# A change to a kernel

A Trainium2 kernel in Tile. Each change is traced through the code before it is run; then its result is given, and at the end why.

## The inputs

From the reference program:

~~~python
D_MODEL = 1024
BATCH = 1
SEQ = 512
DEPTH = 1
DEC_BATCH = 1
DEC_SEQ = 2048
PAST_LEN = 128
HEAD_DIM = 64
N_Q_HEADS = 8
N_KV_HEADS = 2
GQA_GROUP = N_Q_HEADS // N_KV_HEADS
D_ATTN = N_Q_HEADS * HEAD_DIM
D_KV = N_KV_HEADS * HEAD_DIM
WINDOW = 128
BLOCK = 128
POOL_WINDOWS = (2, 4, 8, 16)
N_POOL_GROUPS = len(POOL_WINDOWS)
D_POOL = 256
POOL_GROUP_DIM = D_POOL // N_POOL_GROUPS
D_HYENA = 256
HYENA_ORDER = 2
FILTER_BANDS = 16
FILTER_EMB = 1 + 2 * FILTER_BANDS
FILTER_HIDDEN = 64
N_FILTERS = 2 * HYENA_ORDER
DECAY_FAST_PCT = 0.3
DECAY_SLOW_PCT = 1.5
DECAY_TARGET = 1e-2
SHORT_CONV = 3
D_IN_PROJ = D_ATTN + 2 * D_KV + D_POOL + (HYENA_ORDER + 1) * D_HYENA
D_CAT = D_ATTN + D_POOL + D_HYENA
D_FF = 2816
FFN_CONV = 3
EPS = 1e-6
NEG_INF = -1e30
kernel_name = "hymba_style_bidir_hybrid_encoder"
~~~

The reference program's inputs, by name, type and shape:

~~~text
x_prompt: float32 [1, 512, 1024]
x_sample: float32 [1, 2048, 1024]
norm1_g: float32 [1, 1024]
w_in: float32 [1, 1024, 1792]
q_norm_g: float32 [1, 64]
k_norm_g: float32 [1, 64]
attn_sink: float32 [1, 8]
pool_w: float32 [1, 4, 64, 64]
pool_scale: float32 [1, 256]
hy_conv_w: float32 [1, 3, 768]
hy_conv_b: float32 [1, 768]
filt_w1: float32 [1, 33, 64]
filt_b1: float32 [1, 64]
filt_freq1: float32 [1, 64]
filt_w2: float32 [1, 64, 64]
filt_b2: float32 [1, 64]
filt_freq2: float32 [1, 64]
filt_w3: float32 [1, 64, 1024]
hy_bias: float32 [1, 2, 256]
out_norm_g: float32 [1, 1024]
w_out: float32 [1, 1024, 1024]
norm2_g: float32 [1, 1024]
w_ffn_in: float32 [1, 1024, 5632]
ffn_conv_w: float32 [1, 3, 5632]
ffn_conv_b: float32 [1, 5632]
w_ffn_out: float32 [1, 2816, 1024]
~~~

## The kernel

This version passes the check below. Parts that the changes do not touch are left out, as marked.

~~~python
from contextlib import ExitStack
import itertools
import math
import numpy as np
import concourse.bass as bass
import concourse.tile as tile
from concourse import mybir
from concourse._compat import with_exitstack
F32 = mybir.dt.float32
F32R = mybir.dt.float32r
AF = mybir.ActivationFunctionType
ALU = mybir.AluOpType
PSUM = bass.MemoryType.PSUM
DRAM = bass.MemoryType.DRAM
DM = 1024
KD = DM // 128
# ... lines 17 to 19 left out
EPS = 1e-6
# ... lines 21 to 29 left out
        self.L = L
# ... lines 31 to 36 left out
        self.NB = L // 128
SEQS = {"s": Seq("s", 2048), "p": Seq("p", 512)}
# ... lines 39 to 44 left out
    k1 = np.arange(32, dtype=f8)
# ... lines 46 to 55 left out
    for nm, qs in (("s1a", (0, 2)), ("s1b", (1, 3))):
# ... lines 57 to 71 left out
    for nm, qs in (("i1a", (0, 2)), ("i1b", (1, 3))):
# ... lines 73 to 92 left out
        L, N2, J, R, G, Cp = s.L, s.N2, s.J, s.R, s.G, s.Cp
# ... lines 94 to 165 left out
def _arrays(inputs):
# ... lines 167 to 170 left out
    p = {k: t[k] for k, _ in CONST + MCONST if k in t}
    p["go"], p["fcb"] = cols(x["out_norm_g"][0]), cols(x["ffn_conv_b"][0])
# ... lines 173 to 179 left out
    for h in range(2):
        r = slice(64 * h, 64 * h + 64)
        p["w1"][33 * h:33 * h + 33, r] = x["filt_w1"][0]
        p["w2"][r, r] = x["filt_w2"][0]
    for g in range(4):
        r = slice(64 * (g % 2), 64 * (g % 2) + 64)
        p["poolw"][r, g // 2 * 128 + r.start:g // 2 * 128 + r.stop] = x["pool_w"][0, g]
    p["hyb"][0] = x["hy_bias"][0].reshape(-1)
    two = [np.stack([x[k][0] for k in ks], 1) for ks in (("filt_freq1", "filt_b1", "filt_freq2", "filt_b2"), ("q_norm_g", "k_norm_g", "q_norm_g"))]
    p["fb"], p["qk"] = (np.concatenate([v, v], 0) for v in two)
    p["sink"] = np.broadcast_to(x["attn_sink"][0], (128, 8))
    out = {k: x[k] for k in DIRECT}
    for nm, lay in (("cst", CONST), ("mcst", MCONST)):
        out[nm] = np.ascontiguousarray(np.concatenate([p[k].reshape(128, n) for k, n in lay], 1))
    out.update({k: t[k] for k in TABLES})
    return out
RATIO = 1.2
# ... lines 197 to 204 stand in the diff
class Trunk:
    def __init__(self, ctx, tc, d):
        self.ctx, self.tc, self.nc, self.d = ctx, tc, tc.nc, d
        self.dr = ctx.enter_context(tc.tile_pool(name="dr", bufs=1, space=DRAM, reuse_waits="tile"))
        self.qkv, self.pT, self.kd, self.cat, self.x2, self.act = {}, {}, {}, {}, {}, {}
        for s in SEQS.values():
            n = s.name
            self.qkv[n] = self.dr.tile([s.L, 768], F32, name="qkv" + n)
            self.pT[n] = self.dr.tile([DM, s.L], F32, name="pT" + n)
            self.kd[n] = self.dr.tile([2, 128, 32, s.Cp], F32, name="kd" + n)
            self.cat[n] = self.dr.tile([DM, s.L], F32, name="cat" + n)
            self.x2[n] = self.dr.tile([s.L, DM], F32, name="x2" + n)
            self.act[n] = self.dr.tile([D_FF, s.L], F32, name="act" + n)
    def consts(self, c):
        nc, d = self.nc, self.d
        t = c.tile([128, sum(n for _, n in CONST)], F32, name="cst")
        def ident_load():
            nc.scalar.dma_start(out=t[:, :128], in_=d["cst"][:, :128])
            nc.scalar.dma_start(out=t[:, 128:], in_=d["cst"][:, 128:])
        self.ident_load = ident_load
        self.views(t, CONST)
        self.fcw = self.fcw.rearrange("p (i k) -> p i k", i=3)
        self.mhalf = c.tile([128, 8], F32, name="mhalf")
        nc.vector.memset(self.mhalf, -0.5)
        self.one = c.tile([128, 1], F32, name="one")
        nc.vector.memset(self.one, 1.0)
# ... lines 231 to 248 left out
    def bank(self, i):
        return self.ps.tile([128, 512], F32, tag=f"b{i}", name=f"b{i}")
    def rotate(self, ids):
        it = itertools.cycle(ids)
        return lambda: self.bank(next(it))
    def need(self, key):
        while key not in self.done:
            yield None
    def until(self, t):
        while self.now < t:
            yield None
# ... lines 260 to 262 left out
    def split(self, x, hi, lo):
        nc = self.nc
        self.keep(nc.scalar.activation(hi, x, AF.Copy))
        self.keep(nc.vector.tensor_tensor(lo, x, hi, op=ALU.subtract))
    def mm3(self, ps, lhi, llo, rhi, rlo, start, stop):
        nc = self.nc
        nc.tensor.matmul(ps, lhsT=lhi, rhs=rhi, start=start, stop=False)
        nc.tensor.matmul(ps, lhsT=lhi, rhs=rlo, start=False, stop=False)
        nc.tensor.matmul(ps, lhsT=llo, rhs=rhi, start=False, stop=stop)
    def row(self, pool, src, name):
        t = pool.tile([128, DM], F32, bufs=1, name=name)
        self.nc.sync.dma_start(out=t, in_=src.rearrange("(o f) -> o f", o=1).to_broadcast([128, DM]))
        return t
    def norm_load(self, pool, src, n, bufs):
        x = pool.tile([128, DM], F32, tag="nx", bufs=bufs, name="nx")
        self.nc.sync.dma_start(out=x[:n], in_=src)
        return x
    def norm(self, pool, g, x, n):
        nc = self.nc
        sq = pool.tile([128, DM], F32, tag="nsq", bufs=1, name="nsq")
        ss = pool.tile([128, 1], F32, tag="ss", bufs=3, name="ss")
        self.keep(nc.scalar.activation(sq[:n], x[:n], AF.Square, accum_out=ss[:n]))
        self.keep(nc.vector.tensor_scalar(ss[:n], ss[:n], 1.0 / DM, EPS, op0=ALU.mult, op1=ALU.add))
        r = pool.tile([128, 1], F32, tag="rr", bufs=3, name="rr")
        self.keep(nc.gpsimd.tensor_tensor(r[:n], ss[:n], self.mhalf[:n, 0:1], op=ALU.pow))
        self.keep(nc.vector.scalar_tensor_tensor(x[:n], x[:n], r[:n], g[:n], op0=ALU.mult, op1=ALU.mult))
        return x
    def norm_t(self, xn, n, hi, lo, c0, bank):
        nc = self.nc
        for k0 in range(0, KD, 4):
            ps = bank()
            for i in range(4):
                k = k0 + i
                nc.tensor.transpose(ps[:, i * 128:i * 128 + n], xn[:n, 128 * k:128 * k + 128], self.ident[:n, :n])
            pv = ps.rearrange("p (k t) -> p k t", k=4)[:, :, :n]
# ... lines 298 to 445 stand in the diff
        q = pool.tile([128, 512], F32, tag="q", bufs=1, name="q")
        nc.vector.tensor_scalar(q, x, 1.0 / TWO_PI, MAGIC, op0=ALU.mult, op1=ALU.add)
        nc.vector.tensor_scalar(q, q, MAGIC, None, op0=ALU.subtract)
        for cc in (PI_C1, PI_C2, PI_C3):
            nc.vector.scalar_tensor_tensor(x, q, -cc, x, op0=ALU.mult, op1=ALU.add)
        nc.vector.tensor_scalar(x, x, PI_LIM, -PI_LIM, op0=ALU.min, op1=ALU.max)
    def spectra(self, s, a):
        nc, tc, d = self.nc, self.tc, self.d
        J, G, n = s.J, s.G, s.name
        if "fb" not in self.done:
            self.done.add("fb")
            tc.keep_in_program_order(nc.vector.tensor_tensor(self.fb[:, :, 1], self.fb[:, :, 1], self.fb[:, :, 0], op=ALU.mult))
        with tc.tile_pool(name="spec" + n, bufs=2, side="right", reuse_waits="tile") as pool:
# ... lines 459 to 461 left out
            def first(i):
# ... lines 463 to 482 left out
            for i in range(s.L // 512 + 1):
                nxt = None
                if i < s.L // 512:
                    nxt = first(i)
# ... lines 487 to 544 left out
    def hyena(self, s, jobs, a):
# ... lines 546 to 548 left out
        n, L, R, G, J = s.name, s.L, s.R, s.G, s.J
        C = 128 * len(jobs[0]) // G
# ... lines 551 to 553 left out
        with tc.tile_pool(name="hy" + n, bufs=2, side="right", reuse_waits="tile") as pool:
# ... lines 555 to 603 left out
                    kb = pool.tile([128, nb, C], F32, tag="kb", name="kb")
# ... lines 605 to 714 left out
        n, L = s.name, s.L
# ... lines 716 to 736 left out
                def add(o, x, y):
                    nc.vector.tensor_tensor(o, x, y, op=ALU.add)
# ... lines 739 to 762 left out
        sq = pool.tile([128, 8, 64], F32, tag="sq", bufs=1, name="sq")
        nc.scalar.activation(sq[:, :nh], x, AF.Square)
        ss = pool.tile([128, 8], F32, tag="hss", bufs=2, name="hss")
# ... lines 766 to 770 left out
    def attention(self, s, qb, tb, ob_):
        nc, tc, d = self.nc, self.tc, self.d
        n, L, NB = s.name, s.L, s.NB
        qkv = self.qkv[n].rearrange("(b p) f -> p b f", p=128)
# ... lines 775 to 780 left out
        with tc.tile_pool(name="at" + n, bufs=2, side="right", reuse_waits="tile") as pool:
# ... lines 782 to 849 left out
            def scores(kv, blk, b, ctx):
# ... lines 851 to 854 left out
                k0, k1 = max(0, blk - 1), min(NB, blk + 2)
                nk = (k1 - k0) * 128
# ... lines 857 to 872 left out
                ng = pool.tile([128, 4], F32, tag="ng", name="ng")
                nc.vector.tensor_scalar(ng, mx, -1.0, None, op0=ALU.mult)
                es = pool.tile([128, 4], F32, tag="es", name="es")
                nc.vector.tensor_tensor(es, sk, mx, op=ALU.subtract)
                nc.scalar.activation(es, es, AF.Exp)
                den = pool.tile([128, 4], F32, tag="den", name="den")
                for h in range(4):
                    nc.scalar.activation(sc[h][:, :nk], sc[h][:, :nk], AF.Exp, bias=ng[:, h:h + 1],
                                         accum_out=den[:, h:h + 1])
                nc.vector.tensor_tensor(den, den, es, op=ALU.add)
                nc.vector.reciprocal(den, den)
                for h in range(4):
                    if h < 2:
                        nc.scalar.activation(sc[h][:, :nk], sc[h][:, :nk], AF.Copy, scale=den[:, h:h + 1])
                    else:
                        nc.vector.tensor_scalar(sc[h][:, :nk], sc[h][:, :nk], den[:, h:h + 1], None, op0=ALU.mult)
                for i in range(k1 - k0):
                    todo.append((kv, blk, sc, vv[:, k0 + i - w0, :], i, k1 - k0, self.now + T_SM))
            def product(po, phi, plo, v, i, nkb, kv, blk):
                nc.tensor.matmul(po, lhsT=v, rhs=phi, start=(i == 0), stop=False)
                nc.tensor.matmul(po, lhsT=v, rhs=plo, start=False, stop=(i == nkb - 1))
                if i == nkb - 1:
                    ob = pool.tile([64, 512], F32, tag="ob", name="ob")
                    nc.scalar.activation(ob, po[64:128], AF.Copy)
                    nc.vector.tensor_tensor(ob, po[0:64], ob, op=ALU.add)
# ... lines 898 to 903 stand in the diff
                    yield from self.until(t)
                    ps = tb()
                    for h in range(4):
                        nc.tensor.transpose(ps[:, h * 128:h * 128 + 128], sc[h][:, i * 128:i * 128 + 128], self.ident)
                    phi = pool.tile([128, 512], F32R, tag="phi", name="phi")
                    plo = pool.tile([128, 512], F32R, tag="plo", name="plo")
                    nc.scalar.activation(phi, ps, AF.Copy)
                    nc.vector.tensor_tensor(plo, ps, phi, op=ALU.subtract)
                    if open_:
                        t, args = open_.pop()
                        yield 430
                        yield from self.until(t)
# ... lines 916 to 918 left out
                    open_.append((self.now + T_PT, (self.po, phi, plo, v, i, nkb, kv, blk)))
                    yield 430
            todo, open_ = [], []
            units = [(kv, c, half) for c in range(nch) for kv in range(2) for half in range(2)]
            ctx = yield from prep(*units[0])
            for u, (kv, c, half) in enumerate(units):
                box = []
                def ahead():
                    box.append((yield from prep(*units[u + 1])))
                nxt = ahead() if u + 1 < len(units) else iter(())
                for b in range(2):
                    for cost in itertools.chain(scores(kv, 4 * c + 2 * half + b, b, ctx), outputs(6)):
                        yield cost
                        c2 = next(nxt, None)
                        if c2:
                            yield c2
                yield from nxt
                if box:
# ... lines 937 to 1021 stand in the diff
        with self.tc.tile_pool(name=f"ffp{n}{h0}", bufs=2, side=side, reuse_waits="tile") as pool:
            g2 = self.row(pool, self.d["norm2_g"][0], "g2")
            t, last = h0, None
            while t < h1 or last:
# ... lines 1026 to 1038 stand in the diff
        n, L = s.name, s.L
        hi, lo = hs
        for f in range(NF):
            cvs = []
            for part in range(2):
                m = part * NF + f
                w = pool.tile([128, KD, 128], F32, tag="fw", bufs=2, name="fw")
                nc.sync.dma_start(out=w, in_=d["w_ffn_in"][0, :, m * 128:m * 128 + 128].rearrange("(k p) f -> p k f", p=128))
                whi = pool.tile([128, KD, 128], F32R, tag="fwhi", bufs=3, name="fwhi")
                wlo = pool.tile([128, KD, 128], F32R, tag="fwlo", bufs=3, name="fwlo")
                self.split(w, whi, wlo)
                cv = cvp.tile([128, 1024], F32, tag="cv", bufs=3, name="cv")[:, :T]
                for a, b, c0, c1 in cuts:
                    ps = bank()
                    for k in range(KD):
                        self.mm3(ps[:, :c1 - c0], whi[:, k], wlo[:, k], hi[:, k, c0 - h0:c1 - h0], lo[:, k, c0 - h0:c1 - h0],
                                 k == 0, k == KD - 1)
                        if k < KD - 1:
                            yield 650 * (c1 - c0) / 512
                    nc.scalar.activation(cv[:, a - t0:b - t0], ps[:, a - c0:b - c0], AF.Identity, scale=self.fcw[:, 1, m:m + 1],
                                         bias=self.fcb[:, m:m + 1])
                    for tap in (0, 2):
                        x, y = max(a, 1 - tap), min(b, L + 1 - tap)
                        o = cv[:, x - t0:y - t0]
                        nc.vector.scalar_tensor_tensor(o, ps[:, x + tap - 1 - c0:y + tap - 1 - c0], self.fcw[:, tap, m:m + 1], o,
                                                       op0=ALU.mult, op1=ALU.add)
# ... lines 1065 to 1070 left out
    def wo_load(self, dst, f, raw):
        for h in range(2):
            hs = slice(h * 512, h * 512 + 512)
# ... lines 1074 to 1076 left out
        self.wo[f] = (dst[:, 0], dst[:, 1])
    def act_split(self, pool, raw, tag, bufs):
        hi = pool.tile([128, 512], F32R, tag=tag + "h", bufs=bufs, name=tag + "h")
        lo = pool.tile([128, 512], F32R, tag=tag + "l", bufs=bufs, name=tag + "l")
# ... lines 1081 to 1086 left out
        nc.vector.tensor_tensor(x, ps, x, op=ALU.add)
        nc.sync.dma_start(out=self.d["y_" + n][0, r0:r0 + 128, hs], in_=x)
    def ffn_out(self, units, pool):
        nc, d = self.nc, self.d
        order = []
# ... lines 1092 to 1096 left out
        for u, f0 in order:
# ... lines 1098 to 1104 left out
            for i in range(2):
                whi, wlo = self.wo[f0 + i]
                for t in range(2):
                    ts = slice(i * 256 + t * 128, i * 256 + t * 128 + 128)
                    for h in range(2):
                        hh = slice(h * 512, h * 512 + 512)
# ... lines 1111 to 1115 left out
    def drive(self, main, side, ratio):
        debt = 0.0
        for c in main:
            if c is None:
                c = next(side, -1) if side is not None else None
                if c == -1:
                    side = c = None
                self.now += 200 if c is None else c
                continue
            self.now += c
            debt += c * ratio
            while side is not None and debt > 0:
                c = next(side, -1)
                if c is None:
                    debt = min(debt, CAP)
                    break
                if c < 0:
                    side = None
                else:
                    self.now += c
                    debt -= c + 50
        return side
    def weave(self, x, y):
        for c in x:
            yield c
            c = next(y, None)
            if c:
                yield c
        yield from y
    def mark(self, *key):
        self.done.add(key)
        return
        yield
    def run(self):
        tc, nc, d = self.tc, self.nc, self.d
        S, P = SEQS["s"], SEQS["p"]
        self.done, self.now, self.strict = set(), 0.0, False
        chain = itertools.chain
        c = self.ctx.enter_context(tc.tile_pool(name="const", bufs=1, reuse_waits="tile"))
        self.ps = self.ctx.enter_context(tc.tile_pool(name="ps", bufs=1, space=PSUM, reuse_waits="tile"))
        self.consts(c)
        def pooled(s, a):
            with tc.tile_pool(name="pool" + s.name, bufs=2, side="right", reuse_waits="tile") as pool:
                yield from self.pooling(s, a, pool)
        def big(pool):
# ... lines 1161 to 1171 stand in the diff
            return sets["up" in self.done][0]()
        def att(i):
            return lambda: sets["up" in self.done][1][i]()
        att = [att(i) for i in range(3)]
        big_ = {}
# ... lines 1177 to 1201 stand in the diff
        wctx = ExitStack()
        pool = wctx.enter_context(tc.tile_pool(name="ffw", bufs=1, reuse_waits="tile"))
        cvp = wctx.enter_context(tc.tile_pool(name="cv", bufs=1, reuse_waits="tile"))
        side = self.drive(self.ffn_in(S, pool, cvp, hA, 0, 0, 1024, cuts[0], fb), side, RATIO_P)
        self.drive(side or (), None, 0)
        hB = hview(big(pa))
        prep = self.drive(self.ffn_in(P, pool, cvp, hp, 0, 0, 512, ((0, 512, 0, 512),), fb),
                          self.ffn_prep(S, "right", hB, 1022, 2048, a), 0.1)
        self.drive(prep or (), None, 0)
        hctx.close()
        pb = self.ctx.enter_context(tc.tile_pool(name="pb", bufs=1, side="right", reuse_waits="tile"))
        po = self.ctx.enter_context(tc.tile_pool(name="ffo", bufs=1, side="right", reuse_waits="tile"))
        self.wo = {}
        def wviews(t):
            t = t.rearrange("p a b -> p (a b)")
            return [t[:, i * 2 * DM:(i + 1) * 2 * DM].rearrange("p (a b) -> p a b", a=2) for i in range(8)]
        def raw():
            return po.tile([128, 512], F32, tag="rw", bufs=2, name="rw")
        def load():
            for f, v in enumerate(wviews(big(pb))):
                self.wo_load(v, f, raw)
                yield 4000
        self.drive(self.ffn_in(S, pool, cvp, hB, 1022, 1024, 1024, cuts[1], self.rotate((0, 1, 2, 3, 4))), load(), 0.1)
        wctx.close()
        with tc.tile_pool(name="woB", bufs=1, reuse_waits="tile") as pw:
# ... lines 1227 to 1236 left out
def kernel(**inputs):
# ... lines 1238 to 1242 left out
    for k, a in vals.items():
        arrays[f"in_{k}_dram"] = a
        aps.append(nc.dram_tensor(f"in_{k}_dram", a.shape, mybir.dt.from_np(a.dtype), kind="ExternalInput").ap())
    order = list(vals)
    for i, (k, L) in enumerate((("y_p", 512), ("y_s", 2048))):
        aps.append(nc.dram_tensor(f"out_{i}_dram", (1, L, DM), F32, kind="ExternalOutput").ap())
# ... lines 1249 to 1253 left out
~~~

## The check

Each version is built for the chip and then run in the instruction-level simulator with its race detector on. The run must end, and the outputs must be finite and agree with the reference within bounds. A version can fail by a data race, a semaphore race, a deadlock, NaN or inf, wrong values, a read of memory that it has not written, or a refusal by the build. The simulator fills memory that was never written with NaN and refuses most reads of bytes that still belong to an earlier tile. Tile gives a tile its slot at its first write; tiles of one tag take their slots in the order in which the code first writes them, while other ready work may be reordered; a deadlock over slots is found when the kernel is built.

## Change 1, to the kernel above

~~~diff
--- before.py
+++ after.py
@@ -197,8 +197,8 @@
 RATIO_P = 0.35
 CAP = 2000
 START = 10000
-P1 = (0, 1, 2)
-PAIRS = ((0, 0, range(3)), (2, 0, range(7)), (0, 1, range(3, 7)))
+PACE = 3
+GROUPS = ((0, 4), (4, 6), (6, 8))
 T_NORM, T_SIN, T_RMS, T_SM, T_PT, T_INV, T_CONV, T_EV, T_POOL, T_LOAD = 6500, 6000, 7000, 9000, 2500, 4500, 9000, 2500, 2500, 2000
 LAG = 1
 NXB = 2
@@ -298,148 +298,240 @@
             h = hi[:, k0:k0 + 4, c0:c0 + n]
             self.keep(nc.scalar.activation(h, pv, AF.Copy))
             self.keep(nc.vector.tensor_tensor(lo[:, k0:k0 + 4, c0:c0 + n], pv, h.bitcast(F32), op=ALU.subtract))
-    def proj(self, g, steps):
+            yield 450
+    def front(self):
         nc, tc, d = self.nc, self.tc, self.d
-        order = list(dict.fromkeys(u for _, us in steps for u in us))
-        left = {u: sum(u in us for _, us in steps) for u in order}
-        seen = {u[:2]: set() for u in order}
-        two = ExitStack()
-        with tc.tile_pool(name="proj", bufs=2, reuse_waits="tile") as pool:
-            pools = [pool, two.enter_context(tc.tile_pool(name="proj2", bufs=1, reuse_waits="tile"))]
-            h = {}
-            def rows(u, t):
-                n, c, _ = u
-                r0 = c * 512 + t * 128
-                return self.norm_load(pool, d["x_" + n][0, r0:r0 + 128, :], 128, NXB)
-            def norm(u, t):
-                return self.norm(pool, g1, rows(u, t), 128), self.now + T_NORM
-            def place(u):
-                i = free.pop(0)
-                h[u] = (i, *(pools[i].tile([128, KD, 512], F32R, tag=nm, bufs=1, name=nm) for nm in ("hhi", "hlo")))
-                return h[u][1:]
-            def prep(u):
-                xs = [norm(u, 0), norm(u, 1)]
-                while not free:
-                    yield None
-                hi, lo = place(u)
-                for t in range(4):
-                    x, ts = xs[t]
-                    yield from self.until(ts)
-                    self.norm_t(x, 128, hi, lo, t * 128, g)
-                    if t < 2:
-                        xs.append(norm(u, t + 2))
-                    yield 900
-            def load(m):
-                whi = pool.tile([128, KD, 256], F32R, tag="whi", name="whi")
-                wlo = pool.tile([128, KD, 256], F32R, tag="wlo", name="wlo")
-                wv = d["w_in"][0, :, m * 256:m * 256 + 256].rearrange("(k p) f -> p k f", p=128)
-                def fill():
-                    last = None
-                    for k in range(0, KD + 2, 2):
-                        w = None
-                        if k < KD:
-                            w = pool.tile([128, 2, 256], F32, tag="w", bufs=2, name="w")
-                            nc.sync.dma_start(out=w, in_=wv[:, k:k + 2])
-                        if last is not None:
-                            self.split(last, whi[:, k - 2:k], wlo[:, k - 2:k])
-                        last = w
-                        yield
-                return whi, wlo, fill()
-            def unit(u, m, whi, wlo):
-                n, c, _ = u
-                _, hi, lo = h[u]
-                if m < 3:
-                    for t in range(0, 4, 2):
-                        o = pool.tile([128, 512], F32, tag="o", bufs=2, name="o")
-                        for i in range(2):
-                            ts = slice((t + i) * 128, (t + i) * 128 + 128)
-                            ps = g()
-                            for k in range(KD):
-                                self.mm3(ps[:, :256], hi[:, k, ts], lo[:, k, ts], whi[:, k], wlo[:, k], k == 0, k == KD - 1)
-                                if k % 2 and k < KD - 1:
-                                    yield 650
-                            nc.scalar.activation(o[:, i * 256:i * 256 + 256], ps[:, :256], AF.Copy)
+        S, P = SEQS["s"], SEQS["p"]
+        rows = [(s.name, t) for s in (S, P) for t in range(s.NB)]
+        NT = len(rows)
+        with tc.tile_pool(name="front", bufs=1, reuse_waits="tile") as pool:
+            two = ExitStack()
+            more = two.enter_context(tc.tile_pool(name="front2", bufs=1, reuse_waits="tile"))
+            st = {"chunks": 0, "rows": 0, "hq": None}
+            H, ready, xs, pend = {}, set(), [], []
+            def load(i):
+                n, t = rows[i % NT]
+                return self.norm_load(pool, d["x_" + n][0, t * 128:t * 128 + 128, :], 128, NXB)
+            def wtile(i):
+                return (pool if i < 3 else more).tile([128, 2, KD * 256], F32R, tag=f"W{i}", name=f"W{i}")
+            def raw():
+                return pool.tile([128, 512], F32, tag="raw", bufs=2, name="raw")
+            def fill_in(dst, c0):
+                wv = d["w_in"][0, :, c0:c0 + 256].rearrange("(k p) f -> p k f", p=128)
+                last = None
+                for k in range(0, KD + 2, 2):
+                    w = None
+                    if k < KD:
+                        w = raw().rearrange("p (k f) -> p k f", k=2)
+                        nc.sync.dma_start(out=w, in_=wv[:, k:k + 2])
+                    if last is not None:
+                        self.split(last, dst[:, 0, k - 2:k], dst[:, 1, k - 2:k])
+                    last = w
+                    yield
+            def fill_out(k, dst):
+                last = None
+                go = self.go[:, k:k + 1]
+                for h in range(3):
+                    w = None
+                    if h < 2:
+                        w = raw()
+                        nc.sync.dma_start(out=w, in_=d["w_out"][0, k * 128:k * 128 + 128, h * 512:h * 512 + 512])
+                    if last is not None:
+                        hi, lo = (dst[:, i, h * 512 - 512:h * 512] for i in range(2))
+                        nc.scalar.activation(hi, last, AF.Copy, scale=go)
+                        nc.vector.scalar_tensor_tensor(lo, last, go, hi.bitcast(F32), op0=ALU.mult, op1=ALU.subtract)
+                    last = w
+                    yield
+                wo[k] = (dst[:, 0], dst[:, 1])
+            def wview(t):
+                return t.rearrange("p a (k f) -> p a k f", k=KD)
+            def norm(i, x):
+                xs.append((self.norm(pool, g1, x, 128), self.now + T_NORM))
+            def place(i):
+                if i < NT:
+                    j = i // 2
+                    if i % 2 == 0:
+                        H[j] = (more if j % 2 else pool).tile([128, 2, KD * 256], F32R, tag=f"h{j % 2}", name=f"h{j % 2}")
+                    v = wview(H[j])
+                    return v[:, 0], v[:, 1], i % 2 * 128
+                if i == NT:
+                    st["hq"] = slots()
+                v = st["hq"][i % 2]
+                return v[:, 0], v[:, 1], 0
+            def slots():
+                t = pool.tile([128, 2, KD * 256], F32R, tag="h0", name="h0")
+                return [t[:, i].rearrange("p (a k t) -> p a k t", a=2, k=KD) for i in range(2)]
+            def feed():
+                for i in range(2, 2 * NT):
+                    while (st["chunks"] < i // 2 - 1) if i < NT else (st["chunks"] < NT // 2 - 1 or st["rows"] < i - NT - 1):
+                        yield None
+                    x, t = xs.pop(0)
+                    yield from self.until(t)
+                    yield from self.norm_t(x, 128, *place(i), gt)
+                    if i + 2 < 2 * NT:
+                        norm(i + 2, load(i + 2))
+                    ready.add(i)
+            def also(it):
+                for c in it:
+                    yield c
+                    st["n"] = st.get("n", 0) + 1
+                    if st["n"] % PACE == 0 and pend:
+                        if next(pend[0], -1) == -1:
+                            pend.pop(0)
+                    c = next(bg, None)
+                    if c:
+                        yield c
+            def wait(i):
+                while i not in ready:
+                    yield next(bg, None)
+            def finish(gen):
+                while gen in pend:
+                    if next(pend[0], -1) == -1:
+                        pend.pop(0)
+            def project_p(j, m, w):
+                n, t = rows[2 * j]
+                hv = wview(H[j])
+                ps = g()
+                for hh in range(2):
+                    fs = slice(hh * 128, hh * 128 + 128)
+                    for k in range(KD):
+                        self.mm3(ps[:, hh * 256:hh * 256 + 256], w[:, 0, k, fs], w[:, 1, k, fs], hv[:, 0, k], hv[:, 1, k],
+                                 k == 0, k == KD - 1)
+                        if k % 2 and k < KD - 1:
                             yield 650
-                        r0 = c * 512 + t * 128
+                    if hh:
+                        o = pool.tile([128, DM], F32, tag="o", bufs=2, name="o")[:, :512]
+                        nc.scalar.activation(o, ps, AF.Copy)
                         nc.sync.dma_start(
-                            out=self.qkv[n][r0:r0 + 256, m * 256:m * 256 + 256].rearrange("(t p) f -> p t f", p=128),
-                            in_=o.rearrange("p (t f) -> p t f", t=2))
-                else:
-                    for hh in range(2):
-                        o = pool.tile([128, 512], F32, tag="o", bufs=2, name="o")
+                            out=self.pT[n][m * 256:m * 256 + 256, t * 128:t * 128 + 256].rearrange("(h p) t -> p h t", p=128),
+                            in_=o.rearrange("p (h t) -> p h t", h=2))
+                    yield 650
+            def project_qkv(i, ws):
+                n, t = rows[i - NT]
+                hv = st["hq"][i % 2]
+                o = pool.tile([128, DM], F32, tag="o", bufs=2, name="o")
+                for m in range(3):
+                    if m < 2:
                         ps = g()
-                        for k in range(KD):
-                            fs = slice(hh * 128, hh * 128 + 128)
-                            self.mm3(ps, whi[:, k, fs], wlo[:, k, fs], hi[:, k], lo[:, k], k == 0, k == KD - 1)
-                            if k < KD - 1:
-                                yield 650
-                        nc.scalar.activation(o, ps, AF.Copy)
-                        yield 650
-                        r0 = (m - 3) * 256 + hh * 128
-                        nc.sync.dma_start(out=self.pT[n][r0:r0 + 128, c * 512:c * 512 + 512], in_=o)
-            free, ready = [0, 1], set()
-            bg = None
-            first = order.pop(0)
-            xs = [rows(first, 0)]
+                    for k in range(KD):
+                        self.mm3(ps[:, m % 2 * 256:m % 2 * 256 + 256] if m < 2 else ps[:, :256], hv[:, 0, k], hv[:, 1, k],
+                                 ws[m][:, 0, k], ws[m][:, 1, k], k == 0, k == KD - 1)
+                        if k % 2 and k < KD - 1:
+                            yield 650
+                    if m == 1:
+                        nc.scalar.activation(o[:, :512], ps, AF.Copy)
+                    yield 650
+                nc.scalar.activation(o[:, 512:768], ps[:, :256], AF.Copy)
+                nc.sync.dma_start(out=self.qkv[n][t * 128:t * 128 + 128, :], in_=o[:, :768])
+                if t % 4 == 3:
+                    self.done.add(("qkv", n, t // 4))
+            wp, fills = [], []
+            x0 = [load(0)]
             self.ident_load()
             g1 = self.row(pool, d["norm1_g"][0], "g1")
-            xs.append(rows(first, 1))
-            w = load(steps[0][0])
-            next(w[2])
-            hi, lo = place(first)
+            x0.append(load(1))
+            def add_fill(m):
+                wp.append(wview(wtile(m)))
+                fills.append(fill_in(wp[m], 768 + m * 256))
+                pend.append(fills[m])
+            add_fill(0)
+            next(pend[0])
             self.strict = True
-            for t in range(4):
-                self.norm(pool, g1, xs[t], 128)
-                if t:
-                    next(w[2])
-                self.norm_t(xs[t], 128, hi, lo, t * 128, g)
-                if t < 2:
-                    xs.append(rows(first, t + 2))
-            next(w[2])
+            norm(0, x0[0])
+            norm(1, x0[1])
+            for i in range(2):
+                next(pend[0])
+                for _ in self.norm_t(xs.pop(0)[0], 128, *place(i), self.rotate((0, 1, 2))):
+                    pass
+                ready.add(i)
+            finish(fills[0])
             self.strict = False
-            ready.add(first)
-            for si, (m, us) in enumerate(steps):
-                for _ in w[2]:
-                    pass
-                wn = load(steps[si + 1][0]) if si + 1 < len(steps) else None
-                wait = 0
-                for u in us:
-                    while u not in ready:
-                        if bg is None:
-                            now = order.pop(0)
-                            bg = prep(now)
-                        for c in bg:
-                            yield c
-                        bg = None
-                        ready.add(now)
-                    for c in unit(u, m, *w[:2]):
-                        yield c
-                        wait += 1
-                        if wn and wait % (3 * len(us)) == 1:
-                            next(wn[2], None)
-                        if bg is None and order:
-                            now = order.pop(0)
-                            bg = prep(now)
-                        if bg is not None:
-                            c = next(bg, 0)
-                            if c == 0:
-                                bg = None
-                                ready.add(now)
-                            elif c:
-                                yield c
-                    seen[u[:2]].add(m)
-                    if {0, 1, 2} <= seen[u[:2]]:
-                        self.done.add(("qkv",) + u[:2])
-                    left[u] -= 1
-                    if not left[u]:
-                        free.append(h[u][0])
-                    if all({3, 4, 5, 6} <= v for k, v in seen.items() if k[0] == u[0]):
-                        self.done.add(("pT", u[0]))
-                    if u[0] == "s" and not any(v for k, v in left.items() if k[0] == "s"):
-                        free[:] = [0]
-                        two.close()
-                        self.done.add("room")
-                w = wn
+            for i in range(2, 4):
+                norm(i, load(i))
+            g, gt = self.rotate((0, 1)), self.rotate((2,))
+            bg = feed()
+            wq, fq = [], []
+            for j in range(NT // 2):
+                yield from wait(2 * j + 1)
+                for m in range(4):
+                    if j == 0:
+                        if m < 3:
+                            add_fill(m + 1)
+                        finish(fills[m])
+                    yield from also(project_p(j, m, wp[m]))
+                    if j == NT // 2 - 1 and m < 3:
+                        wq.append(wview(wtile(m)))
+                        fq.append(fill_in(wq[m], m * 256))
+                        pend.append(fq[m])
+                st["chunks"] += 1
+                if j == S.NB // 2 - 1:
+                    self.done.add(("pT", "s"))
+            self.done.add(("pT", "p"))
+            two.close()
+            self.done.add("room")
+            wo = {}
+            late = None
+            for i in range(NT, 2 * NT):
+                yield from wait(i)
+                if i == NT:
+                    for f in fq:
+                        finish(f)
+                for c in also(project_qkv(i, wq)):
+                    yield c
+                    if late is None and ("c", "s") in self.done:
+                        late = two.enter_context(tc.tile_pool(name="front3", bufs=1, reuse_waits="tile"))
+                        for k in range(3):
+                            pend.append(fill_out(k, late.tile([128, 2, DM], F32R, name=f"wo{k}")))
+                st["rows"] += 1
+            yield from self.need(("c", "s"))
+            if late is None:
+                late = two.enter_context(tc.tile_pool(name="front3", bufs=1, reuse_waits="tile"))
+                for k in range(3):
+                    pend.append(fill_out(k, late.tile([128, 2, DM], F32R, name=f"wo{k}")))
+            for i in range(3):
+                v = wtile(i).rearrange("p a f -> p (a f)").rearrange("p (w a f) -> p w a f", w=2, a=2)
+                for h in range(2):
+                    k = 3 + 2 * i + h
+                    if k < KD:
+                        pend.append(fill_out(k, v[:, h]))
+            hv = slots()
+            def prep(t):
+                ts = slice(t * 128, t * 128 + 128)
+                ca = pool.tile([128, DM], F32, tag="nx", bufs=NXB, name="ca").rearrange("p (k t) -> p k t", k=KD)
+                nc.sync.dma_start(out=ca, in_=self.cat["s"][:, ts].rearrange("(k p) t -> p k t", p=128))
+                x = pool.tile([128, DM], F32, tag="o", bufs=2, name="x")
+                nc.sync.dma_start(out=x, in_=d["x_s"][0, ts, :])
+                sq = pool.tile([128, DM], F32, tag="nsq", bufs=1, name="osq").rearrange("p (k t) -> p k t", k=KD)
+                return self.out_prep(ca, sq, hv[t % 2][:, 0], hv[t % 2][:, 1]) + (x,)
+            def ahead(t):
+                yield from self.need(("at", "s", t))
+                box.append(prep(t))
+            def rest():
+                while pend:
+                    if next(pend[0], -1) == -1:
+                        pend.pop(0)
+                    yield from self.until(self.now + T_LOAD)
+            box = []
+            g = self.rotate((0, 1, 2))
+            more_w = rest()
+            for _ in itertools.takewhile(lambda _: len(wo) < 3, more_w):
+                yield None
+            yield from ahead(0)
+            ready_at = self.now + T_NORM
+            for t in range(S.NB):
+                hi, lo, sq, x = box.pop(0)
+                yield from self.until(ready_at)
+                r = self.out_scale(pool, g, sq, GROUPS)
+                nxt = ahead(t + 1) if t + 1 < S.NB else iter(())
+                next(nxt, None)
+                for c in self.out_product(g, hi, lo, x, r, GROUPS, wo, more_w):
+                    yield c
+                    next(nxt, None)
+                yield from nxt
+                ready_at = self.now + (0 if t else T_NORM)
+                nc.sync.dma_start(out=self.x2["s"][t * 128:t * 128 + 128, :], in_=x)
+                self.done.add(("x2", "s", t))
+            two.close()
     def filt_sin(self, pool, ps, li, x):
         nc = self.nc
         nc.scalar.activation(x, ps, AF.Identity, scale=self.fb[:, li, 0:1], bias=self.fb[:, li, 1:2])
@@ -898,6 +990,8 @@
                     nc.sync.dma_start(
                         out=self.cat[n][kv * 256:kv * 256 + 256, blk * 128:blk * 128 + 128].rearrange("(h p) t -> p h t", p=64),
                         in_=ob.rearrange("p (h t) -> p h t", h=4))
+                    if kv:
+                        self.done.add(("at", n, blk))
             def outputs(keep):
                 while len(todo) > keep:
                     kv, blk, sc, v, i, nkb, t = todo.pop(0)
@@ -937,85 +1031,70 @@
                     ctx = box[0]
             yield from outputs(0)
             product(*open_.pop()[1])
-    def out_proj(self, s, bank, side, groups, src, key, bufs):
+    def out_prep(self, ca, sq, hi, lo):
+        nc = self.nc
+        nc.gpsimd.tensor_tensor(sq, ca, ca, op=ALU.mult)
+        self.split(ca, hi, lo)
+        for k0, k1 in GROUPS:
+            w = (k1 - k0) // 2
+            while w:
+                nc.gpsimd.tensor_tensor(sq[:, k0:k0 + w], sq[:, k0:k0 + w], sq[:, k0 + w:k0 + 2 * w], op=ALU.add)
+                w //= 2
+        return hi, lo, sq
+    def out_scale(self, pool, bank, sq, groups):
+        nc = self.nc
+        ps = bank()
+        ss = pool.tile([128, 3], F32, tag="oss", bufs=2, name="oss")
+        for i, (k0, k1) in enumerate(groups):
+            nc.tensor.matmul(ps[:, i:i + 1], lhsT=sq[:, k0], rhs=self.one, start=True, stop=True)
+            nc.vector.tensor_scalar(ss[:, i:i + 1], ps[:, i:i + 1], 1.0 / (128 * (k1 - k0)), EPS, op0=ALU.mult, op1=ALU.add)
+        r = pool.tile([128, 3], F32, tag="or", bufs=3, name="or")
+        nc.gpsimd.tensor_tensor(r, ss, self.mhalf[:, :3], op=ALU.pow)
+        return r
+    def out_product(self, bank, hi, lo, x, r, groups, wo, more=iter(())):
+        nc = self.nc
+        for h in range(2):
+            hs = slice(h * 512, h * 512 + 512)
+            for i, (k0, k1) in enumerate(groups):
+                ps = bank()
+                for k in range(k0, k1):
+                    while k not in wo:
+                        yield next(more)
+                    self.mm3(ps, hi[:, k], lo[:, k], wo[k][0][:, hs], wo[k][1][:, hs], k == k0, k == k1 - 1)
+                    if k < k1 - 1:
+                        yield 650
+                nc.vector.scalar_tensor_tensor(x[:, hs], ps, r[:, i:i + 1], x[:, hs], op0=ALU.mult, op1=ALU.add)
+                yield 650
+    def out_proj(self, s, bank, src, key):
         nc, tc, d = self.nc, self.tc, self.d
         n, L = s.name, s.L
-        kb, ke = groups[0][0], groups[-1][1]
-        nk = ke - kb
-        with tc.tile_pool(name=f"outp{n}{kb}", bufs=bufs, side=side, reuse_waits="tile") as pool:
+        with tc.tile_pool(name=f"outp{n}", bufs=1, side="right", reuse_waits="tile") as pool:
             wo, raws = {}, {}
-            for k in range(kb, ke + 2):
-                if k < ke:
+            for k in range(KD + 2):
+                if k < KD:
                     raws[k] = pool.tile([128, DM], F32, tag="ca" if k % 2 else "ox", name="raw")
                     nc.sync.dma_start(out=raws[k], in_=d["w_out"][0, k * 128:k * 128 + 128, :])
                     yield from self.until(self.now + T_LOAD)
-                if k - 2 >= kb:
+                if k >= 2:
                     j = k - 2
                     hi, lo = (pool.tile([128, DM], F32R, bufs=1, name=f"ow{nm}{j}") for nm in ("hi", "lo"))
                     nc.scalar.activation(hi, raws[j], AF.Copy, scale=self.go[:, j:j + 1])
                     nc.vector.scalar_tensor_tensor(lo, raws[j], self.go[:, j:j + 1], hi.bitcast(F32), op0=ALU.mult, op1=ALU.subtract)
                     wo[j] = (hi, lo)
             yield from self.need((key, n))
-            def prep(t):
+            for t in range(L // 128):
                 ts = slice(t * 128, t * 128 + 128)
-                ca = pool.tile([128, DM], F32, tag="ca", name="ca")
-                ca = ca[:, :nk * 128].rearrange("p (k t) -> p k t", k=nk)
-                nc.sync.dma_start(out=ca, in_=self.cat[n][kb * 128:ke * 128, ts].rearrange("(k p) t -> p k t", p=128))
+                ca = pool.tile([128, DM], F32, tag="ca", name="ca").rearrange("p (k t) -> p k t", k=KD)
+                nc.sync.dma_start(out=ca, in_=self.cat[n][:, ts].rearrange("(k p) t -> p k t", p=128))
                 x = pool.tile([128, DM], F32, tag="ox", name="ox")
                 nc.sync.dma_start(out=x, in_=src[ts, :])
-                sq = pool.tile([128, nk, 128], F32, tag="osq", bufs=1, name="osq")
-                nc.scalar.activation(sq, ca, AF.Square)
-                hi = pool.tile([128, nk, 128], F32R, tag="chi", name="chi")
-                lo = pool.tile([128, nk, 128], F32R, tag="clo", name="clo")
-                self.split(ca, hi, lo)
-                for k0, k1 in groups:
-                    k0, w = k0 - kb, (k1 - k0) // 2
-                    while w:
-                        nc.gpsimd.tensor_tensor(sq[:, k0:k0 + w], sq[:, k0:k0 + w], sq[:, k0 + w:k0 + 2 * w], op=ALU.add)
-                        w //= 2
-                return hi, lo, x, sq
-            def scale(sq):
-                ps = bank()
-                ss = pool.tile([128, 3], F32, tag="oss", bufs=2, name="oss")
-                for i, (k0, k1) in enumerate(groups):
-                    nc.tensor.matmul(ps[:, i:i + 1], lhsT=sq[:, k0 - kb], rhs=self.one, start=True, stop=True)
-                    nc.vector.tensor_scalar(ss[:, i:i + 1], ps[:, i:i + 1], 1.0 / (128 * (k1 - k0)), EPS, op0=ALU.mult, op1=ALU.add)
-                r = pool.tile([128, 3], F32, tag="or", bufs=3, name="or")
-                ng = len(groups)
-                nc.gpsimd.tensor_tensor(r[:, :ng], ss[:, :ng], self.mhalf[:, :ng], op=ALU.pow)
-                return r
-            def before(t):
-                if kb:
-                    yield from self.need(("x2", n, t, kb))
-            yield from before(0)
-            nxt = prep(0)
-            yield from self.until(self.now + T_NORM)
-            r = scale(nxt[3])
-            for t in range(L // 128):
-                hi, lo, x, _ = nxt
-                ready = 0
-                if t + 1 < L // 128 and bufs > 1:
-                    nxt = prep(t + 1)
-                    ready = self.now + T_NORM
-                for h in range(2):
-                    hs = slice(h * 512, h * 512 + 512)
-                    for i, (k0, k1) in enumerate(groups):
-                        ps = bank()
-                        for k in range(k0, k1):
-                            self.mm3(ps, hi[:, k - kb], lo[:, k - kb], wo[k][0][:, hs], wo[k][1][:, hs], k == k0, k == k1 - 1)
-                            if k < k1 - 1:
-                                yield 650
-                        nc.vector.scalar_tensor_tensor(x[:, hs], ps, r[:, i:i + 1], x[:, hs], op0=ALU.mult, op1=ALU.add)
-                        yield 650
+                sq, hi, lo = (pool.tile([128, KD, 128], dt, tag=nm, name=nm) for nm, dt in (("osq", F32), ("chi", F32R), ("clo", F32R)))
+                self.out_prep(ca, sq, hi, lo)
+                yield from self.until(self.now + T_NORM)
+                r = self.out_scale(pool, bank, sq, GROUPS)
+                yield from self.out_product(bank, hi, lo, x, r, GROUPS, wo)
                 nc.sync.dma_start(out=self.x2[n][t * 128:t * 128 + 128, :], in_=x)
-                self.done.add(("x2", n, t, ke))
-                if t + 1 < L // 128:
-                    if bufs == 1:
-                        yield from before(t + 1)
-                        nxt = prep(t + 1)
-                        ready = self.now + T_NORM
-                    yield from self.until(ready)
-                    r = scale(nxt[3])
+                self.done.add(("x2", n, t))
     def ffn_prep(self, s, side, hs, h0, h1, bank):
         n = s.name
         hi, lo = hs
@@ -1026,13 +1105,12 @@
                 nxt = None
                 if t < h1:
                     e = min(h1, t // 128 * 128 + 128)
-                    yield from self.need(("x2", n, t // 128, KD))
+                    yield from self.need(("x2", n, t // 128))
                     nxt = (self.norm(pool, g2, self.norm_load(pool, self.x2[n][t:e, :], e - t, 2), e - t), e - t, hi, lo, t - h0, bank), self.now + T_NORM
                     t = e
                 if last:
                     yield from self.until(last[1])
-                    self.norm_t(*last[0])
-                    yield 900
+                    yield from self.norm_t(*last[0])
                 last = nxt
     def ffn_in(self, s, pool, cvp, hs, h0, t0, T, cuts, bank):
         nc, d = self.nc, self.d
@@ -1161,11 +1239,9 @@
             return pool.tile([128, 2, KD * 1026], F32R, tag="h", name="h")
         def hview(t):
             return [t[:, i, :KD * 1026].rearrange("p (k t) -> p k t", k=KD) for i in range(2)]
-        A, B, C = (0, 4), (4, 6), (6, 8)
         cuts = (((0, 343, 0, 344), (343, 685, 342, 686), (685, 1024, 684, 1026)),
                 ((1024, 1365, 1022, 1366), (1365, 1707, 1364, 1708), (1707, 2048, 1706, 2048)))
         mc = self.ctx.enter_context(tc.tile_pool(name="mconst", bufs=1, side="right", reuse_waits="tile"))
-        g = self.rotate((0, 1, 2))
         sets = {False: (self.rotate((3, 4, 5, 6, 7)), [self.rotate(b) for b in ((3, 4), (5, 6), (7,))]),
                 True: (self.rotate((4, 5, 6, 7)), [self.rotate(b) for b in ((4, 5), (6,), (7,))])}
         def a():
@@ -1177,25 +1253,22 @@
         def norm_s():
             big_["pa"] = pa = self.ctx.enter_context(tc.tile_pool(name="pa", bufs=1, side="right", reuse_waits="tile"))
             big_["hA"] = hA = hview(big(pa))
-            yield from self.weave(self.out_proj(S, a, "right", (C,), self.x2["s"], "c", 1),
-                                  chain(self.ffn_prep(S, "right", hA, 0, 1026, a), self.mark("hA")))
+            yield from self.ffn_prep(S, "right", hA, 0, 1026, a)
+            self.done.add(("hA",))
         hctx, hp = ExitStack(), []
         def prep_p():
             yield from self.need("up")
             hpool = hctx.enter_context(tc.tile_pool(name="hP", bufs=1, reuse_waits="tile"))
             hp.extend(hpool.tile([128, KD, 512], F32R, name=f"hp{i}") for i in range(2))
             yield from self.ffn_prep(P, "right", hp, 0, 512, a)
-        steps = [(m, [("s", i, k), ("s", i + 1, k)]) for i, k, ms in PAIRS for m in ms]
-        steps += [(m, [("p", 0, 0)]) for m in (3, 4, 5, 6, 0, 1, 2)]
         def consts():
             yield from self.until(START)
             self.mixer_consts(mc)
-        side = chain(consts(), self.spectra(S, a), self.attention(S, *att), pooled(S, a), self.mark("ab", "s"),
-                     self.hyena(S, [[0], [1]], a), self.mark("c", "s"), norm_s(), self.spectra(P, a), self.attention(P, *att),
+        side = chain(consts(), self.spectra(S, a), self.spectra(P, a), pooled(S, a), self.hyena(S, [[0], [1]], a), self.mark("c", "s"),
+                     self.attention(S, *att), norm_s(), self.need("up"), self.attention(P, *att),
                      pooled(P, a), self.hyena(P, [[0, 1]], a), self.mark("cat", "p"),
-                     self.out_proj(P, a, "right", (A, B, C), d["x_p"][0], "cat", 1), prep_p())
-        main = chain(self.proj(g, steps), self.out_proj(S, g, "left", (A, B), d["x_s"][0], "ab", 2), self.need(("hA",)))
-        side = self.drive(main, side, RATIO)
+                     self.out_proj(P, a, d["x_p"][0], "cat"), prep_p())
+        side = self.drive(chain(self.front(), self.need(("hA",))), side, RATIO)
         self.done.add("up")
         pa, hA = big_["pa"], big_["hA"]
         fb = self.rotate((0, 1, 2, 3))
~~~

### Trace

1. The hunks in order.
 - Constants: `P1`, `PAIRS` go; `PACE`, `GROUPS` come.
 - `norm_t`: becomes a generator (`yield 450`).
 - `proj` becomes `front`: pools front/front2/front3, tags `W0..W3`, `h0`, `h1`, `raw`, `nx`, `nsq`, `o`; PSUM tags b0, b1 and b2.
 - `product`: new key `("at", n, blk)`.
 - `out_proj`: split into `out_prep`, `out_scale`, `out_product`; squares move to GpSimd.
 - `ffn_prep`: key `("x2", n, t)`, `yield from self.norm_t`.
 - `run`: new side order, weave gone, `front` as main.

2. `norm_t` as a generator: is any call left that never iterates it? The printed calls are `for _ in self.norm_t(...)` at the start, `yield from` in `feed`, and `yield from` in `ffn_prep`. All iterate it. This closes.

3. Row feeding. S has 16 row tiles and P 4, so NT = 20. Rows 0 and 1 go to chunk 0 (`h0`), then `feed` handles 2..39. Could chunk j overwrite chunk j-2 too early? The gate `st["chunks"] < i // 2 - 1` holds row 4 (j=2, `h0`) until chunks >= 1, so chunk 0 has been issued. Middle: row 10 (j=5, `h1`) needs chunks >= 4. For i=20, chunks >= 9 means chunk 8, the last `h0` user, is finished when `slots()` takes `h0`. Row 22 needs rows >= 1, matching slot 0 of `hq`; row 39 needs rows >= 18. `nx` has two slots, and `load(i + 2)` follows the transposes of row i. No self-wait appears.

4. Weight fills. `add_fill(0)`, then `finish(fills[0])` before use; at j=0, `finish(fills[m])` precedes `project_p(0, m, ...)`. At j=9, `wq` takes W0..W2, each after its last `project_p`, and `finish(f)` at i=20 precedes the reads. `pend` is served from its head only, so the two `raw` slots serve one fill at a time. W shapes: 2 x 2048 viewed as 2 x 8 x 256, correct. This closes.

5. `project_p`: `ps = g()` is taken once, before the `hh` loop. Group hh=0 fills columns 0:256 and stops; group hh=1 starts on 256:512. The Trainium skill's PSUM page says `first_mm` clears written bits over the whole bank, but not data; as hh=0 has ended, its sums survive. The copy `nc.scalar.activation(o, ps, AF.Copy)` reads 512 columns, all written in that tile. Closed.

6. `project_qkv`: is the same packing kept? The lines are `for m in range(3): if m < 2: ps = g()`, then mm3 into `ps[:, m % 2 * 256:m % 2 * 256 + 256] if m < 2 else ps[:, :256]`.
 - Unit i=20, m=0: `g()` yields a tile on one of b0/b1, call it X. mm3 writes X columns 0:256. m is not 1, so no copy.
 - m=1: the condition `m < 2` is true again, so `g()` yields a new tile Y on the other bank. mm3 writes Y columns 256:512 only.
 - `if m == 1: nc.scalar.activation(o[:, :512], ps, AF.Copy)` reads Y columns 0:512. Columns 0:256 of Y have no write under tile Y.
 - m=2: `g()` is not called; mm3 writes Y columns 0:256, after the copy has been issued.

7. Could those columns hold the m=0 product after all? The rotation is `self.rotate((0, 1))`, so X and Y are different tags and different banks; m=0 wrote X, and no line reads X. Y's physical bank was last fully written by an earlier tile of the same tag, from `project_p`: 40 calls precede the first `project_qkv`, so X is b0 and Y is b1, last used by the 40th `project_p`. Its finite sums remain as bytes of that earlier tile. Y takes the slot with its first write at m=1, and that write covers only 256:512. The `start` flag clears bits, not data, so it initialises nothing in 0:256.

8. Does it repeat? Each unit calls `g()` twice, so b0 gets m=0 and b1 gets m=1 in all 20 units. From unit two on, b1 columns 0:256 carry the previous unit's m=2 product under an older tile. Were the read let through, `o[:, 0:256]`, the query columns for the first four heads, would be wrong in every row. The fault lies on the straight path, without any branch on timing.

9. Remaining places. `("at", n, blk)` is set at `kv` = 1 after the cat DMA; units run c, then kv, then half, so kv=0 of the block precedes it. Pooling and hyena of S precede attention in the side chain, so `cat["s"]` rows are complete before `prep`. This holds.

10. Output weights: `fill_out` sets `wo[k]` after its last split; `out_product` waits with `while k not in wo: yield next(more)`. The last `wo` entry is set before `rest` can end, so the iterator is not run dry. `wtile(i)` viewed w=2, a=2, f=1024 holds k=3..7. Squares on GpSimd read `ca` and write `sq`, both SBUF: legal. `nsq` has one slot, and `ahead(t + 1)` runs after `out_scale(t)` has read it.

11. Driver: front waits for `("c", "s")`, which needs pT and room, both set earlier. `norm_s` needs x2 tiles 0..8, set by front, which keeps yielding. `need("up")` in the side comes after hA is set. No generator cycle is seen.

12. Space, with norm_s beside front: W 49152, h0 16384, raw 4096, nx 8192, nsq 4096, o 8192, g1 4096 make 94208; front3 24576; pa 65664; ffp 16384. The sum is 200832 bytes before small columns and the constant pools, against about 212992 usable. The constant layouts are in lines left out, so the total cannot be formed.

13. Weighing: the certain fault is `if m < 2: ps = g()` in `project_qkv`, which makes the copy at m=1 read 256 columns of a PSUM tile that the tile never wrote and whose bytes belong to an earlier tile. The simulator is expected to refuse that read at the first qkv row, before wrong values can reach an output. Wrong queries would be the next result if the read passed; space is an unformed, lesser risk.

Verdict before the run: it reads memory that it has not written, or goes out of bounds (chance of passing: 3 in 100).

### Result

The version read memory that it had not written, or went out of bounds.

~~~text
RuntimeError: Attempt to read data for psum tensor b1_4070 (id: 224) accessed memory that's potentially conflicting with
  - b1_3943 (line 250, id: 222)
~~~

## Trying a fix

Steps 6 and 7 found this. In the message, b1_4070 (id 224) fits tile Y, read by the `m == 1` copy; b1_3943 (id 222, line 250) fits the last `project_p` tile. Units 0 and 1 must share one bank, and unit 2 must open another.

~~~diff
--- before.py
+++ after.py
@@ -412,5 +412,5 @@
                 o = pool.tile([128, DM], F32, tag="o", bufs=2, name="o")
                 for m in range(3):
-                    if m < 2:
+                    if m != 1:
                         ps = g()
                     for k in range(KD):
~~~

With `if m != 1`, m=0 fills columns 0:256 and m=1 fills 256:512 of one tile, so the 512-column copy reads written bytes; m=2 takes the other bank. Each unit still calls `g()` twice, and no SBUF size changes. The second `start` comes after the first group has ended, so its sums survive. The build had already finished; a later race or wrong value in the output projection remains the risk, and a moderate one. Chance of passing: 80 in 100.

The patched version passed the check.

The run confirms that one changed condition cures the fault: the copy at `m == 1` now reads 512 columns written in its own tile, and no later race or wrong value appeared. The patched version was not run on a chip. Nothing of the change is given up: the packed copy stays, with two `g()` calls per row tile. The units 0, 1 and 2 that the try opens with are the values of `m`, not row tiles. No other place to mend shows in the printed lines, since `project_p` already takes one tile for both halves.

## Why change 1 failed

The deciding rule is the checker's: most reads of bytes that still belong to an earlier tile are refused, and this copy's read is one of them. Before the change, `proj` took a bank for each product of the qkv columns (`m < 3`) and copied only `ps[:, :256]`, the columns just written.

Sharing the tile is safe because the first group has ended and, by the Trainium skill's PSUM page, the second `start` clears bits, not data.

A chip would be harmed too: by the code, query columns 0:256 would take stale sums (not run).

The trace in hindsight. Steps 6 and 7 decided it: a new tile for each half of the copied pair, and b1 as the copied bank after 10 x 4 = 40 earlier calls. The message bears both out. The step 8 outcome, four heads of stale queries, was not run. The space total in step 12 rests on left-out constant layouts; the failing read was refused in the simulator, after the build had gone through, so the space was enough for the build. The failing run settled nothing about the later output stage, but the patched version keeps those lines and passed.

To carry over. When two matmul groups are packed into one PSUM tile and copied out together, walk the loop index through the condition that takes a new tile, and check that every column of the copy was written, before the copy, under the tile being read. Here `m == 2` did write columns 0:256 of the same tile, but only after the copy.
